# A change to a kernel

A Trainium2 kernel in Tile. Each change is traced through the code before it is run; then its result is given, and at the end why.

## The inputs

From the reference program:

~~~python
D_MODEL = 1024
BATCH = 1
SEQ = 1024
DEPTH = 1
HEAD_DIM = 64
N_HEADS_NA = 8
N_HEADS_DIL = 8
N_HEADS = N_HEADS_NA + N_HEADS_DIL
D_NA = N_HEADS_NA * HEAD_DIM
D_DIL = N_HEADS_DIL * HEAD_DIM
D_MIX = D_NA + D_DIL
D_FF = 2816
GRID_W = 64
NA_KH = 8
NA_KW = 16
NA_COL_BLOCK = 16
NA_COL_SPAN = 32
DIL_PATTERNS = ((128, 1), (512, 4), (2048, 16))
DIL_QBLOCK = 128
T5_BUCKETS = 32
T5_MAX_DIST = 1024
NORM_EPS = 1e-6
MASK_VALUE = -1e30
kernel_name = 'hybrid_na_dilated_macaron_layer'
_drawn_inputs = setup_inputs
def setup_inputs(seed: int = 0) -> dict:
    key = jax.random.key(seed)
    ks = jax.random.split(key, 20)
    def nrm(k, shape, scale):
        return jax.random.normal(k, shape, jnp.float32) * scale
    def gain(k, shape):
        return 1.0 + 0.05 * jax.random.normal(k, shape, jnp.float32)
    return {
        'x': nrm(ks[0], (BATCH, SEQ, D_MODEL), 1.0),
        'ffn1_pre_g': gain(ks[1], (DEPTH, D_MODEL)),
        'ffn1_w_gate': nrm(ks[2], (DEPTH, D_MODEL, D_FF), D_MODEL ** -0.5),
        'ffn1_w_up': nrm(ks[3], (DEPTH, D_MODEL, D_FF), D_MODEL ** -0.5),
        'ffn1_w_down': nrm(ks[4], (DEPTH, D_FF, D_MODEL), D_FF ** -0.5),
        'ffn1_post_g': gain(ks[5], (DEPTH, D_MODEL)),
        'mix_pre_g': gain(ks[6], (DEPTH, D_MODEL)),
        'w_qkv': nrm(ks[7], (DEPTH, D_MODEL, 3 * D_MIX), D_MODEL ** -0.5),
        'na_rel_bias': nrm(ks[8], (DEPTH, N_HEADS_NA, 2 * NA_KH - 1, 2 * NA_KW - 1), 0.5),
        't5_rel_bias': nrm(ks[9], (N_HEADS_DIL, T5_BUCKETS), 0.5),
        'na_out_g': gain(ks[10], (DEPTH, D_NA)),
        'dil_out_g': gain(ks[11], (DEPTH, D_DIL)),
        'w_out': nrm(ks[12], (DEPTH, D_MIX, D_MODEL), D_MIX ** -0.5),
        'mix_post_g': gain(ks[13], (DEPTH, D_MODEL)),
        'ffn2_pre_g': gain(ks[14], (DEPTH, D_MODEL)),
        'ffn2_w_gate': nrm(ks[15], (DEPTH, D_MODEL, D_FF), D_MODEL ** -0.5),
        'ffn2_w_up': nrm(ks[16], (DEPTH, D_MODEL, D_FF), D_MODEL ** -0.5),
        'ffn2_w_down': nrm(ks[17], (DEPTH, D_FF, D_MODEL), D_FF ** -0.5),
        'ffn2_post_g': gain(ks[18], (DEPTH, D_MODEL)),
    }
def setup_inputs(seed=0):
    import zlib
    import numpy as np
    out = dict(_drawn_inputs(seed))
    spreads = {}
    factors = {'ffn2_post_g': 3.675}
    for name, (base, spread) in spreads.items():
        noise = np.random.default_rng([zlib.crc32(name.encode()), seed]).standard_normal(out[name].shape)
        drawn = base * np.exp(spread * noise) if base else spread * noise
        out[name] = jnp.asarray(drawn.astype(out[name].dtype))
    for name, factor in factors.items():
        out[name] = (out[name] * factor).astype(out[name].dtype)
    return out
~~~

## The kernel

This version passes the check below. Parts that the changes do not touch are left out, as marked.

~~~python
from collections import deque
from contextlib import ExitStack
import numpy as np
import concourse.bass as bass
import concourse.tile as tile
from concourse import mybir
from concourse.masks import make_identity
F32 = mybir.dt.float32
F32R = mybir.dt.float32r
I32 = mybir.dt.int32
AF = mybir.ActivationFunctionType
ALU = mybir.AluOpType
PSUM = bass.MemoryType.PSUM
SP, POOL, DVE, ACT = [getattr(mybir.EngineType, e) for e in ("SP", "Pool", "DVE", "Activation")]
SEQ, D, DFF = 1024, 1024, 2816
P, T = 128, 512
# ... lines 17 to 20 left out
NP = 4
# ... lines 22 to 27 left out
class Ctx:
    def __init__(self, tc):
        self.tc, self.nc = tc, tc.nc
        self.todo = deque()
        self.units, self.fillers = deque(), deque()
        self.left, self.rate, self.debt, self.pbs = 0, 0, 0, 0
        self.steps, self.sums = deque(), deque()
    def step(self):
        if self.sums:
            self.sums.popleft()()
        if self.steps:
            self.steps.popleft()()
    def tick(self, n=1):
        for _ in range(min(n, len(self.todo))):
            self.todo.popleft()()
    def flush(self):
        self.tick(len(self.todo))
        while self.steps or self.sums:
            self.step()
    def unit(self, turn, outs):
        self.units.append((turn, outs))
# ... lines 49 to 54 left out
        if len(self.units) >= 5:
            self.units.popleft()[1]()
    def fill(self, n):
        for _ in range(min(n, len(self.fillers))):
            self.fillers.popleft()()
    def behind(self, f, *engines):
        with ExitStack() as st:
            for e in engines:
                st.enter_context(self.tc.issue_after(next(
                    i for i in reversed(self.nc.cur_bb.bb.instructions) if i.engine == e)))
            f()
# ... lines 66 to 78 left out
class Weights:
    def __init__(self, c, srcs):
        self.c, self.srcs, self.raw, self.ready = c, deque(srcs), deque(), deque()
    def fetch(self):
        if self.srcs:
            raw = self.c.wp.tile([P, 1024], F32, tag="raw", name="wraw", bufs=2)
            self.c.nc.sync.dma_start(raw, self.srcs.popleft())
            self.raw.append(raw)
    def split(self):
        for f in self.steps(1):
            f()
    def steps(self, n):
        c, nc = self.c, self.c.nc
        raw = self.raw.popleft()
        hi, lo = [c.wp.tile([P, 1024], F32R, tag=t, name="w" + t, bufs=4) for t in ("hi", "lo")]
        def part(i):
            sl = slice(i * 1024 // n, (i + 1) * 1024 // n)
            nc.scalar.copy(hi[:, sl], raw[:, sl])
            nc.vector.tensor_sub(lo[:, sl], raw[:, sl], hi[:, sl].bitcast(F32))
            if i == n - 1:
                self.ready.append((hi, lo))
                self.fetch()
        return [lambda i=i: part(i) for i in range(n)]
    def next(self):
        return self.ready.popleft()
def rstd_of(c, ss, n, more=None):
    nc, k = c.nc, ss.shape[1]
    h, y, e = [c.small.tile([P, 4], F32, tag=t, name=t)[:, :k] for t in ("v", "y", "e")]
    if more is not None:
        nc.vector.scalar_tensor_tensor(h, ss, 0.5 / n, more, op0=ALU.mult, op1=ALU.add)
# ... lines 109 to 134 left out
def transpose_in(c, x, hi, lo):
    ps = transposed(c, x)
    c.nc.scalar.copy(hi, ps)
    c.nc.vector.tensor_sub(lo, ps, hi.bitcast(F32))
    return ps
class Operand:
# ... lines 141 to 149 left out
    def norm(self, ts, xs):
        n = []
        self.c.behind(lambda: n.extend(self.squares(ts, xs)), ACT)
        self.c.sums.append(lambda: self.scale(*n))
# ... lines 154 to 160 left out
    def scale(self, ts, xs, xns, ss):
        r = rstd_of(self.c, ss[:, :len(ts)], D)
        for i, n in enumerate(zip(ts, xs, xns)):
# ... lines 164 to 166 left out
            else:
                self.c.sums.append(f)
    def tile(self, t, x, xn, r):
        c, nc = self.c, self.c.nc
        c.behind(lambda: nc.vector.scalar_tensor_tensor(xn, x, r, self.gain, op0=ALU.mult, op1=ALU.mult),
                 *((DVE,) if self.tied else ()))
        self.parts[t] = deque(((A11, xn[:, :T]), (A12, xn[:, T:])))
        if t == 4 or t > 4 and c.xn:
            self.early_half(t)
# ... lines 176 to 183 left out
    def put(self, t):
        for i in range(2):
            self.c.steps.append(lambda: self.one(t))
    def one(self, t, later=None):
        c = self.c
        while not self.parts.get(t):
            c.sums.popleft()()
        b, src = self.parts[t].popleft()
        cols = slice(t % 4 * P, t % 4 * P + P)
        if t < 4:
# ... lines 194 to 198 left out
            def keep():
                c.nc.scalar.copy(raw[:, i], ps)
                c.nc.gpsimd.dma_start(self.saved[t][:, i], raw[:, i].rearrange("p k x -> p (k x)"))
            if later is None:
                ps = transposed(c, src)
                if c.xn:
                    c.nc.scalar.copy(hi, ps)
                keep()
                if not c.xn:
                    c.nc.scalar.copy(hi, raw[:, i])
                c.nc.vector.tensor_sub(lo, raw[:, i], hi.bitcast(F32))
            else:
                ps = transpose_in(c, src, hi, lo)
                later.append(keep)
        elif b == A11:
            while self.open == c.deep:
                c.sums.popleft()()
# ... lines 216 to 219 left out
    def left_half(self, t, src):
        c = self.c
        s = c.xp.tile([P, 4, 4, P], F32, tag="s", name="s", bufs=c.deep)
        c.nc.scalar.copy(s[:, 0], transposed(c, src, t > 4))
        self.half[t] = s, self.half[t]
    def right_half(self, t, src, cols):
# ... lines 226 to 229 left out
        def split(b, x):
            hi, lo = [h[:, :, cols] for h in self.x[b]]
            nc.scalar.copy(hi, x)
# ... lines 233 to 244 left out
        c.sums.extend([lambda: (sub(s2, s1, a11), split(S2, s2)), lambda: split(S1, s1),
# ... lines 246 to 261 left out
def spread_gain(c, t, row, one):
    nc = c.nc
    copies = []
    for h in range(2):
# ... lines 266 to 268 left out
        copies.append(lambda sl=sl, ps=ps: nc.scalar.copy(t[:, sl], ps))
# ... lines 270 to 292 left out
def nat_fillers(c, x, part, halves):
    for g in halves:
        ws = []
        for t in range(4):
            acc = []
            for k in (0, 2):
                def filler(g=g, t=t, k=k, ws=ws, acc=acc):
                    ws.extend(() if ws else nat_weights(c))
                    if g != halves[0] and t in (1, 2) and k:
                        c.behind(c.w.split, DVE, ACT)
                    acc.extend(() if acc else [nat_bank(c)])
                    for i in (k, k + 1):
                        nat_mm(c, acc[0], x, t, i, ws, True, True)
                    if k:
                        c.nc.scalar.copy(part[:, t, g * T:(g + 1) * T], acc[0])
                c.fillers.append(filler)
    return ws
class RightSums:
# ... lines 311 to 319 left out
    def steps(self):
        return [lambda: self.load(0)] + [lambda i=i: self.c.behind(lambda: self.sums(i), DVE)
                                                for i in range(len(self.pairs))]
# ... lines 323 to 329 left out
class PairGemm:
    def __init__(self, c, op, srcs, early, sink):
        self.c, self.op, self.srcs, self.early, self.sink = c, op, srcs, early, sink
        self.n, self.raw, self.w, self.kept, self.own, self.before, self.s1 = len(srcs), {}, {}, {}, None, 1, None
    def tied(self, f):
        self.c.behind(f, *self.sink.ties)
# ... lines 336 to 342 left out
    def split(self, raw, tag, pool=None):
        c, nc = self.c, self.c.nc
        hi, lo = [(pool or c.wr).tile(list(raw.shape), F32R, tag=tag + p, name="w" + p) for p in ("hi", "lo")]
        nc.scalar.copy(hi, raw)
# ... lines 347 to 365 left out
    def keep(self, ps, tag):
        s = self.c.sp.tile([P, T], F32, tag=tag, name=tag)
        self.c.nc.scalar.copy(s, ps)
# ... lines 369 to 381 left out
    def ahead(self, begun=(), ready=None, hold=False):
        c, nc = self.c, self.c.nc
        late = None
# ... lines 385 to 387 left out
        for b in range(self.early):
# ... lines 389 to 391 left out
            if b + 1 not in self.w:
                self.c.behind(lambda: self.split_left(b + 1), *(self.sink.late if b else ()))
# ... lines 394 to 398 left out
            if late:
                late()
            def late(tie=(), hold=False, b=b, a=a, w=w):
                s1 = None if b >= len(begun) else a
                if s1 is not None:
                    a = self.bank()
                self.mm(a, w, 1, A12, s1 is None)
                if hold:
                    return lambda: self.sink.first(b, a, True, s1, tie)
                self.sink.first(b, a, True, s1, tie)
            c.tick()
        if ready:
            c.behind(self.begin, DVE, ACT)
        return late((ACT,) if ready else (), hold)
# ... lines 413 to 436 left out
    def begin(self):
        direct, second, sums, *self.more = self.prepare(0)
        direct()
        second()
        self.c.behind(sums, DVE, ACT)
    def begin_rest(self):
        for step in self.more:
# ... lines 444 to 447 left out
    def run(self, final=None):
        c, nc, sp = self.c, self.c.nc, self.c.sp
        last = None
        if self.s1 is None:
            self.load_first()
        for b in range(self.n):
            w, early = self.w.pop(b), b < self.early
            direct, second, sums, rest = self.prepare(b + 1)
            if early:
# ... lines 457 to 464 left out
                if last:
                    last()
# ... lines 467 to 473 left out
                if not b:
                    self.c.behind(direct, DVE)
                    second()
            else:
# ... lines 478 to 480 left out
                if last:
                    last()
# ... lines 483 to 486 left out
                self.sink.first(b, pb, False, s1)
# ... lines 488 to 498 left out
            if final and b == self.n - 1 and self.sink.soon:
                final = final()
                c.behind(lambda: self.sink.second(b, a, u2 if early else None), DVE)
            else:
                self.sink.second(b, a, u2 if early else None)
            def last(b=b, d=d, w=w, u2=u2, c22=c22, rest=rest):
                self.mm(d, w[B22], 1, A22, True)
                c21 = c.cp.tile([P, T], F32, tag="c", name="c21")
                c.behind(lambda: nc.vector.tensor_add(c21, d, u2), *((DVE,) if self.sink.soon and b == self.n - 1 else ()))
                rest()
                self.sink.last(b, c21, c22, final)
# ... lines 510 to 512 left out
        last()
class GatePairs:
    ties, late, deep, soon = (), (), 3, True
# ... lines 516 to 519 left out
    def first(self, b, ps, keep, s1=None, tie=()):
# ... lines 521 to 527 left out
        c.behind(lambda: nc.scalar.activation(sg, ps, AF.Silu), *tie)
# ... lines 529 to 532 left out
    def tile(self):
        return self.c.cp.tile([P, T], F32, tag="g1", name="sg", bufs=3)
# ... lines 535 to 550 left out
    def last(self, b, gate, up, final):
        c, nc = self.c, self.c.nc
        nc.scalar.activation(gate, gate, AF.Silu)
        if b == NF - 1:
            c.behind(final, DVE, ACT)
# ... lines 556 to 569 left out
class Passes:
    def __init__(self, c, n, left, right, take, last=None):
        self.c, self.left, self.right, self.take = c, left, right, take
        self.own = not isinstance(left, Operand)
        groups = [list(range(i, min(i + 4, n))) for i in range(0, n, 4)]
        self.groups = [groups] * 6 + [last or groups]
        self.groups[0] = [groups[0][:2], groups[0][2:]] + groups[1:]
        self.todo = deque((p, g[j:j + 2]) for p in range(7) for g in self.groups[p] for j in range(0, len(g), 2))
        self.ready = deque()
    def fetch(self, w=None, raws=()):
        c, nc = self.c, self.c.nc
        p, ids = self.todo.popleft()
        a, b = PASSES[p]
        m, raws = len(ids), deque(raws)
# ... lines 584 to 586 left out
        for side in range(1 + self.own):
            raw = raws.popleft() if raws else c.pw.tile([P, 2, T], F32, tag="raw", name="praw")
# ... lines 589 to 594 left out
            nc.scalar.copy(hi, raw[:, :m])
            nc.vector.tensor_sub(lo, raw[:, :m], hi.bitcast(F32))
        for j, i in enumerate(ids):
            lhs = [x[:, j, :] for x in w[0]] if self.own else [h[:, i, :] for h in self.left.x[a]]
            self.ready.append((lhs, [x[:, j, :] for x in w[-1]]))
# ... lines 600 to 602 left out
    def run(self, *which, upto=6):
        c = self.c
        for p in which:
# ... lines 606 to 609 left out
            for gi, g in enumerate(groups):
                self.fetched(len(g) + 1, upto)
                ops = [self.ready.popleft() for _ in g]
# ... lines 613 to 632 left out
def combine(c, halves, rows):
    nc = c.nc
    first = c.ha.tile([P, 4, 2, T], F32, tag="ha", name="ha")
    second = c.second = c.hb.tile([P, 4, 2, T], F32, tag="hb", name="hb")
    c11, c12 = first[:, :, 0], first[:, :, 1]
    c21, c22 = second[:, :, 0], second[:, :, 1]
    def take(p, t, ps):
        a = PASSES[p][0]
        if a == A11:
            nc.scalar.copy(c21[:, t], ps)
        elif a == A12:
            nc.scalar.copy(c11[:, t], ps)
# ... lines 645 to 649 left out
        elif a == S4:
            nc.vector.tensor_add(c12[:, t], ps, c21[:, t])
            halves(t, 1, c12[:, t])
            rows(t, first[:, t])
# ... lines 654 to 661 left out
class Finish:
    def __init__(self, c, src, dst, gain, op, last=False):
        self.c, self.src, self.dst, self.gain, self.op, self.last = c, src, dst, gain, op, last
        self.ss = c.small.tile([P, 8, 2], F32, tag="fss", name="fss", bufs=1)
        self.xs = {}
    def half(self, t, g, h):
        sumsq(self.c, h, self.ss[:, t, g:g + 1])
        to = h
        if self.last and t >= 4 and g == 0:
            to = self.part = self.c.xp.tile([P, T], F32, tag="hm", name="hm")
        self.c.nc.vector.tensor_mul(to, h, self.gain[:, g * T:(g + 1) * T])
    def load(self):
# ... lines 674 to 678 left out
        c.behind(lambda: c.nc.scalar.activation(self.q[:, 0:1], c.ident[:, :1], AF.Sqrt), ACT)
    def end(self, t, h):
# ... lines 681 to 687 left out
        for g, queue in enumerate((nc.sync, nc.scalar)):
            sl = slice(g * T, g * T + T)
            nc.vector.scalar_tensor_tensor(x[:, sl], h[:, sl] if g else self.part, r, x[:, sl], op0=ALU.mult, op1=ALU.add)
# ... lines 691 to 699 left out
    def rest(self, ts, h):
# ... lines 701 to 707 left out
        c.sums.extend(wait + [lambda t=t, x=x: add(t, x) for t, x in zip(ts, xs)])
        if self.op is not None:
            c.sums.append(lambda: self.op.norm(ts, xs))
# ... lines 711 to 730 left out
def bias_steps(c, rel, t5, onehot, lncount, cmask):
# ... lines 732 to 735 left out
    def step(turn, f, *args):
        at.setdefault(turn, []).append(lambda: c.behind(lambda: f(*args), POOL))
    def tile(tag, n):
        return c.bp.tile([P, T], F32, tag=tag, name=tag)[:, :n]
# ... lines 740 to 756 left out
    def clear(h):
# ... lines 758 to 760 left out
        nc.gpsimd.dma_start(c.nb[h:h + 4, :, 0].rearrange("h p r e -> p h (r e)"),
# ... lines 762 to 764 left out
    def rows(r):
        r0 = min(max(r - 4, 0), 8)
        nc.gpsimd.dma_start(c.nb[:, r * 8:r * 8 + 8, 0, r0:r0 + 8, :].rearrange("h c r e -> c h (r e)"),
                            stk[:, :, r0 - r + 7:r0 - r + 15, :].rearrange("c h r e -> c h (r e)"))
    def masked(h):
# ... lines 770 to 772 left out
        if h:
            t = got.pop(h - 1)
            nc.gpsimd.tensor_add(t, t, got["mask"])
            nc.gpsimd.dma_start(c.nb[h - 1, :, 1].rearrange("p r e -> p (r e)"), t)
        if h < 8:
            got[h] = tile("lc" if h % 2 else "oh", 384)
            nc.gpsimd.dma_start(got[h], c.nb[h, :, 0].rearrange("p r e -> p (r e)"))
# ... lines 780 to 788 left out
    c.toeplitz = [lambda i=i, q=q: c.behind(lambda: toeplitz(i, q), POOL) for i in range(2) for q in range(4)]
    return at, [lambda h=h: c.behind(lambda: masked(h), POOL) for h in range(9)]
class QKPairs:
    ties, late, deep, soon = (DVE,), (ACT,), 2, False
    def __init__(self, c):
        self.c = c
    def first(self, b, ps, keep, s1=None, tie=()):
# ... lines 796 to 803 left out
    def last(self, b, q, k, final):
        self.put(b, 0, 1, q)
    def put(self, b, kind, h, x):
# ... lines 807 to 809 left out
        strip = kind == 0 and p < NP
        parts = [e[:, 0], e[:, 1]]
        if kind and p >= NP:
# ... lines 813 to 822 left out
        nc.scalar.copy(parts[0], x)
        (nc.gpsimd if strip and h and b == 7 else nc.vector).tensor_sub(parts[1], x, parts[0].bitcast(F32))
        d = c.qk[p][kind]
        if kind and p >= NP:
# ... lines 827 to 834 left out
            nc.gpsimd.dma_start(d[:, :, h * T:(h + 1) * T], e.bitcast(F32))
def load_stack(c, p, hd, pool, bufs):
    nc = c.nc
    st = pool.tile([P, 3, SEQ], F32R, tag="st", name="st", bufs=bufs)
    rows = slice(hd * 64, hd * 64 + 64)
    q, k = c.qk[p]
    to = st.bitcast(F32)
    nc.gpsimd.dma_start(to[:, 0, :], q[rows].rearrange("r j n -> (r j) n"))
    kr = k[rows]
    nc.sync.dma_start(to[:, 1:3, :], bass.AP(tensor=kr.tensor, offset=kr.offset,
                                             ap=[[2 * SEQ, 64], [0, 2], [1, 2 * SEQ]]))
    return st
def by_residue(copy, to, x):
    copy(to.rearrange("p (r t) -> p r t", r=4), x.rearrange("p (t r) -> p r t", r=4))
def by_residue_in_64(copy, to, x):
    copy(to.rearrange("p (u r t) -> p u r t", r=4, t=16), x.rearrange("p (u t r) -> p u r t", r=4, t=16))
def q_by_residue(c, copy, st, pool=None):
    q = (pool or c.op).tile([P, SEQ], F32R, tag="q", name="q", bufs=1 if pool else 2)
    by_residue(copy, q, st[:, 0])
    return q
def softmax_rows(c, ps, bias, s, ex, pout, neg, den):
    c.nc.vector.tensor_tensor_reduce(out=s, in0=ps, in1=bias, scale=-1.0, scalar=3e38,
                                     op0=ALU.add, op1=ALU.min, accum_out=neg)
    c.nc.scalar.activation(pout, ex, AF.Exp, bias=neg, scale=-1.0, accum_out=den)
def transpose_blocks(c, src, n, eng):
    nc = c.nc
    ps = c.pst.tile([P, 4, P], F32, tag="tr", name="ptp")
    for j in range(n):
        nc.tensor.transpose(ps[:, j, :], src[:, j * P:(j + 1) * P], c.ident)
    pt = c.ptp.tile([P, 4, P], F32, tag="pt", name="pt")
    (nc.scalar.copy if eng else nc.vector.tensor_copy)(pt[:, :n], ps[:, :n])
    return pt
class DilPair:
    def __init__(self, c, p, then):
        self.c, self.p, self.pi, self.then = c, p, p - NP, then
        nc, pi = c.nc, self.pi
        vp = c.vp[p % 2]
        self.va = vp.tile([P, 11, P], F32, tag="va", name="va", bufs=1)
        self.vb = vp.tile([P, 4, 2, P], F32, tag="vb", name="vb", bufs=1)
        v = c.v[1][:, pi * P:(pi + 1) * P]
        for j in range(2):
            for ci in range(4):
                nc.sync.dma_start(self.vb[:, ci, j],
                                  v[j * T:j * T + T].rearrange("(u c t) f -> c u t f", c=4, t=16)[ci])
        for u0, n, t0 in ((0, 7, 64), (7, 1, 0), (10, 1, SEQ - P)):
            nc.sync.dma_start(self.va[:, u0:u0 + n], v[t0:t0 + n * P].rearrange("(u t) f -> t u f", t=P))
        for j, t0 in enumerate((P, SEQ - P - 64)):
            nc.gpsimd.memset(self.va[64 - 64 * j:P - 64 * j, 8 + j], 0.0)
            nc.sync.dma_start(self.va[64 * j:64 * j + 64, 8 + j], v[t0:t0 + 64])
    def outputs(self):
        c = self.c
        self.oa = c.op.tile([P, 8, P], F32, tag="oa", name="oa")
        if self.pi:
            self.sa = c.op.tile([P, 8, 4], F32, tag="sa", name="sa")
        self.ob = c.op.tile([P, 8, RW], F32, tag="ob", name="ob")
    def bias(self, hd):
        c, nc = self.c, self.c.nc
        g = c.gp.tile([P, 3, 384], F32, tag="g", name="g")
# ... lines 893 to 914 stand in the diff
                    c.next_pb())]
            else:
                ps = c.pss.tile([P, 2, 256], F32, tag="s", name="sp")
                s = c.pp.tile([P, 2, 256], F32, tag="s", name="s")
                pb = s
            todo, m = [], 192 if (part, quad, un) == (0, 1, 0) else 256
            if m < 256:
                ps, s = [x.rearrange("p a b -> p (a b)")[:, :2 * m].rearrange("p (a b) -> p a b", a=2) for x in (ps, s)]
                pb = s
            for j, blk in enumerate(self.blocks(part, quad, un)):
                out, sj = ps[:, j], s[:, j]
                ex, pj = sj, pb[:, j]
                if part:
                    ci, jh = blk // 2, blk % 2
                    lhs = q[:, blk * P:(blk + 1) * P]
                    keys = [st[:, i, ci * 256:(ci + 1) * 256] for i in (1, 2)]
                    bias = g[:, 1, 128 - 128 * jh:384 - 128 * jh]
                else:
                    k0 = max(blk * P - 64, 0)
                    lhs = st[:, 0, blk * P:(blk + 1) * P]
                    keys = [by_c[:, i, k0 // 64:(k0 + m) // 64] for i in (1, 2)]
                    x0 = k0 - blk * P + 128
                    bias = g[:, 0, x0:x0 + m]
                for i in range(2):
                    nc.tensor.matmul(out if part else out.rearrange("p (u c t) -> p u c t", c=4, t=16), lhs, keys[i],
                                     start=i == 0, stop=i == 1)
                stt, o0 = (self.ob, P) if part else (self.sa, 0)
                at = blk % 2 * 4 + blk // 2 if part else blk
                todo.append((out, bias, sj, ex, pj, stt[:, at, o0 + hd:o0 + hd + 1],
                             stt[:, at, o0 + 2 + hd:o0 + 3 + hd]))
            for args in todo:
                softmax_rows(c, *args)
            pt, on_act = [], un and not first
            c.unit(lambda s=pb, un=un, pt=pt, on_act=on_act, n=m // 64: pt.append(
                       transpose_blocks(c, s.rearrange("p a b -> p (a b)"), n, on_act)),
                   lambda un=un, pt=pt: self.outs(hd, part, quad, un, pt[0], po))
    def blocks(self, part, quad, un):
        return ((quad * 4 + un * 2, quad * 4 + un * 2 + 1) if part else
                (((1, 2), (5, 6)), ((0, 7), (3, 4)))[quad][un])
    def outs(self, hd, part, quad, un, pt, po):
        c, nc = self.c, self.c.nc
        if un == 0:
            po.append(c.pso.tile([P, 4, P], F32, tag="o", name="po"))
        po, f = po[0], slice(hd * 64, hd * 64 + 64)
        if (part, quad, un) == (0, 1, 0):
            nc.tensor.matmul(po[:, 0:4:3, f], pt[:, 1, :], self.va[:, 8:10, f], start=True, stop=False,
                             skip_group_check=True)
            for j in range(2):
                nc.tensor.matmul(po[:, 3 * j, f], pt[:, 2 * j, :], self.va[:, 7 + 3 * j, f], start=False, stop=True,
                                 skip_group_check=True)
        else:
            for j, blk in enumerate(self.blocks(part, quad, un)):
                o = 1 + j if quad and not part else un * 2 + j
                for t in range(2):
                    rhs = self.vb[:, blk // 2, t, :] if part else self.va[:, blk - 1 + t, :]
                    nc.tensor.matmul(po[:, o], pt[:, 2 * j + t, :], rhs, start=t == 0, stop=t == 1)
        if un == 0:
            return
        to = self.oa.rearrange("p (a b) w -> p a b w", a=2)[:, :, 0:4:3, f] if quad else (
            self.oa.rearrange("p (a b) w -> p a b w", a=2)[:, :, 1:3, f])
        got = po[:, :, f]
        if part:
            to = self.ob.rearrange("p (j c) w -> p c j w", j=2)[:, 2 * quad:2 * quad + 2, :, f]
# ... lines 978 to 980 left out
        (nc.scalar.copy if quad else nc.vector.tensor_copy)(to, got)
        if hd and part:
            self.regroup(quad)
        c.tick()
        if (hd, part, quad) == (1, 0, 1):
            c.todo.extend([lambda: None] + [lambda: c.behind(self.merge, DVE, ACT)])
    def regroup(self, quad):
        c, nc, rg = self.c, self.c.nc, self.c.rg[self.pi]
        nc.sync.dma_start(rg.rearrange("(j i c) w -> i j (c w)", j=2, c=4)[:, :, 2 * quad * RW:2 * (quad + 1) * RW],
                          self.ob.rearrange("p (j c) w -> p j (c w)", j=2)[:, :, 2 * quad * RW:2 * (quad + 1) * RW])
        if quad:
# ... lines 992 to 996 left out
    def merge(self):
# ... lines 998 to 1000 left out
        na, nb = sa[:, :, 0:2], obn[:, :, P:P + 2]
        nc.vector.tensor_tensor(mn, na, nb, op=ALU.min)
        nc.vector.tensor_sub(w[:, 0], mn, na)
        nc.vector.tensor_sub(w[:, 1], mn, nb)
# ... lines 1005 to 1020 left out
        def add():
            nc.vector.tensor_add(hv(c.og[1][:, :, self.pi * P:(self.pi + 1) * P]), a4, b4)
        c.todo.extendleft(([self.then] if self.then else []) + [lambda: c.behind(add, DVE), lambda: None,
                          lambda: c.behind(products, POOL)] + ([] if self.then else [lambda: None]))
def na_v(c, p):
    vs = c.vp[0].tile([P, 8, P], F32, tag="v" + "ab"[p % 2], name="vs")
    c.nc.sync.dma_start(vs, c.v[0][:, p * P:(p + 1) * P].rearrange("(p s) f -> p s f", s=8))
    return vs
def store_strips(c, t, h):
    for r in range(2):
        to = c.v[0][(2 * t + r) * 64:(2 * t + r + 1) * 64].rearrange("(c s) f -> s c f", s=8)
        c.nc.gpsimd.dma_start(to, h[r * 64:r * 64 + 64])
def na_bias(c, p, hd):
    nb = c.gp.tile([P, 2, 384], F32, tag="g", name="nb")
    c.nc.sync.dma_start(nb, c.nb[2 * p + hd].rearrange("p i r e -> p i (r e)"))
    return nb
def na_head(c, p, hd, og, vs, st, nb, late, done):
    nc = c.nc
    kv = [st[:, 1 + i].rearrange("p (r w) -> p r w", r=16) for i in range(2)]
    for s in range(8):
        if s == 5:
            late()
        if s % 4 == 0:
            stt = c.at.tile([P, 2, 4], F32, tag="st", name="stt")
            po = []
        u = s % 4
        k0, k1 = max(s - 1, 0), min(s + 2, 8)
        n = k1 - k0
        lhs = st[:, 0, s * P:(s + 1) * P]
        ps = c.pss.tile([P, 512], F32, tag="s", name="sp")
        pv = ps[:, :n * P].rearrange("p (r e) -> p r e", r=16)
        for i in range(2):
            nc.tensor.matmul(pv, lhs, kv[i][:, :, k0 * 8:k1 * 8], start=i == 0, stop=i == 1)
        bias = nb[:, 1 if n == 3 else 0].rearrange("p (r e) -> p r e", r=16)
        e0 = (k0 - (s - 1)) * 8
        sb = c.pp.tile([P, 384], F32, tag="s", name="sb")
        pb = c.next_pb()[:, :384]
        sv = sb[:, :n * P].rearrange("p (r e) -> p r e", r=16)
        softmax_rows(c, pv, bias[:, :, e0:e0 + n * 8], sv, sv.rearrange("p r (d c) -> p r d c", d=n),
                     pb[:, :n * P].rearrange("p (d r c) -> p r d c", d=n, r=16),
                     stt[:, 0, u:u + 1], stt[:, 1, u:u + 1])
        pt = []
        def outs(s=s, u=u, k0=k0, n=n, pt=pt, stt=stt, po=po):
            if u == 0:
                po.append(c.pso.tile([P, 4, P], F32, tag="o", name="po"))
            for j in range(n):
                nc.tensor.matmul(po[0][:, u], pt[0][:, j, :], vs[:, k0 + j, :], start=j == 0, stop=j == n - 1)
            if u < 3:
                if u == 1:
                    c.tick()
                return
            rd = c.at.tile([P, 4], F32, tag="rd", name="rd")
            nc.vector.reciprocal(rd, stt[:, 1])
            f0 = p * P + hd * 64
            nc.vector.tensor_mul(og[:, s - 3:s + 1, f0:f0 + 64], po[0][:, :, hd * 64:hd * 64 + 64],
                                 rd.unsqueeze(2).broadcast_to([P, 4, 64]))
            done(s // 4)
            c.tick()
        c.unit(lambda s=s, n=n, pb=pb, pt=pt: pt.append(transpose_blocks(c, pb, n, s % 2)), outs)
class GroupNorm:
    def __init__(self, c, og, b0, gain, strip, ot, two=True):
        self.c, self.og, self.b0, self.gain, self.strip, self.ot = c, og, b0, gain, strip, ot
        self.ss = c.small.tile([P, 4, 1 + two], F32, tag="gss", name="gss")
    def squares(self, cols, part, which=range(4)):
        c = self.c
        for i in which:
            junk = c.at.tile([P, 512], mybir.dt.bfloat16, tag="junk", name="junk", bufs=1)
            o = self.og[:, self.b0 + i, cols]
            c.nc.scalar.activation(junk[:, :o.shape[-1]], o, AF.Square, accum_out=self.ss[:, i, part:part + 1])
    def fast(self, cols, part):
        nc = self.c.nc
        for i in range(4):
            o = self.og[:, self.b0 + i, cols]
            junk = self.c.at.tile([P, 64], F32, tag="sq", name="sq", bufs=1)
            self.c.behind(lambda: nc.vector.tensor_tensor_reduce(
                out=junk, in0=o, in1=o, scale=1.0, scalar=0.0, op0=ALU.mult, op1=ALU.add,
                accum_out=self.ss[:, i, part:part + 1]), DVE)
# ... lines 1098 to 1102 left out
    def scaled(self, i):
        o = self.og[:, self.b0 + i, :]
        self.c.nc.vector.scalar_tensor_tensor(o, o, self.r[:, i:i + 1], self.gain, op0=ALU.mult, op1=ALU.mult)
    def put(self, i):
        c, nc, b, ot = self.c, self.c.nc, self.b0 + i, self.ot
        o = self.og[:, b, :]
# ... lines 1109 to 1115 left out
        for hf in range(2):
            src = ps[:, :, hf * 64:hf * 64 + 64].rearrange("p k (r c) -> p k r c", r=8)
            hi, lo = [ot[hf][:, j].rearrange("p k (r s c) -> p k r s c", r=8, s=8)[:, :, :, b, :] for j in range(2)]
            nc.scalar.copy(hi, src)
            nc.vector.tensor_sub(lo, src, hi.bitcast(F32))
def layer(tc, a, out):
    nc = tc.nc
    c = Ctx(tc)
    with ExitStack() as ctx:
        def pool(name, bufs, stack=ctx, **kw):
# ... lines 1126 to 1131 left out
        def ordered(*more):
            return tc.manual_schedule(engines={mybir.EngineType.PE, *more})
# ... lines 1134 to 1140 left out
        c.nb = c.dr.tile([8, P, 2, 16, 24], F32, name="nb")
        c.qk = [[c.dr.tile([P, 2, SEQ], F32, name=f"qk{p}_{k}") for k in range(2)] for p in range(8)]
        c.rg = [c.dr.tile([SEQ, RW], F32, name=f"rg{p}") for p in range(NP)]
        c.v = [c.dr.tile([SEQ, 512], F32, name=f"v{g}") for g in range(2)]
# ... lines 1145 to 1160 left out
        def down_sums(w, ts):
            return RightSums(c, [([w[g, i].rearrange("p (j x) -> p j x", j=2) for g in range(2)], ts[i])
                                 for i in range(NPAIR)]).steps()
        def value_sums(w, ts):
            return RightSums(c, [([w[g, i // 2:i // 2 + 3:2, :, i % 2 * T:i % 2 * T + T].rearrange("j p x -> p j x")
                                   for g in range(2)], ts[i]) for i in range(4)]).steps()
        def plan(n, at):
# ... lines 1168 to 1170 left out
            c.todo.extend(turn(at.get(i, ())) for i in range(n))
        def spread(steps, n, skip=0):
            m, n = len(steps), n - skip
            plan(n + skip, {skip + k: steps[m * k // n:m * (k + 1) // n] for k in range(n)})
# ... lines 1175 to 1188 left out
        def ffn(which, op, prep, pg, get, turns, sums, more, post, pre, src, dst, begin=None, tables=()):
# ... lines 1190 to 1214 left out
            for i, f in enumerate(sums):
                tables.setdefault(NF - 1 - len(sums) + i, []).append(f)
            plan(NF, tables)
            prep2, ps = sub(), []
            def final():
# ... lines 1220 to 1222 left out
                ps.append(Passes(c, NPAIR, pg.sink.g, get, None,
# ... lines 1224 to 1247 left out
            steps = more[:1]
            for i, f in enumerate(more[1:]):
                steps += masks[2 * i:2 * i + 2] + [f]
            spread(steps + masks[2 * len(more[1:]):], 62, 12)
            c.todo[7] = lambda f=c.todo[7]: (f(), c.behind(
# ... lines 1253 to 1273 left out
        heads = [(p, hd) for p in QK_ORDER for hd in range(2)]
        pairs, stacks, loaded = {}, deque(), deque()
        stacked, rest = iter(range(16)), iter(heads)
        def load_st():
            i = next(stacked, None)
            if i is not None:
                own = i < 9 and i % 3 == 2
                stacks.append(load_stack(c, *heads[i], c.op if own else c.stk, 1 if own else 2))
        def load_rest():
            p, hd = next(rest, (None, None))
            if p is None:
                return
            if hd == 0:
                pairs[p] = DilPair(c, p, attended if p == 2 * NP - 1 else None) if p >= NP else na_v(c, p)
            loaded.append((pairs[p], stacks.popleft(), pairs[p].bias(hd) if p >= NP else na_bias(c, p, hd)))
# ... lines 1289 to 1291 left out
        def next_head(i):
# ... lines 1293 to 1296 left out
            return loaded.popleft()
        def queued(f):
            c.behind(f, SP, POOL)
# ... lines 1300 to 1303 left out
        with ExitStack() as order:
            order.enter_context(ordered(DVE, ACT))
# ... lines 1306 to 1326 left out
            def begin(pg):
# ... lines 1328 to 1348 left out
                def scaled(r, h, *ts):
                    for t in ts:
# ... lines 1351 to 1353 left out
                        if not h:
                            op0.parts[t] = deque(((A11, xn[t][:, :T]), (A12, xn[t][:, T:])))
                def parts(b):
                    raw = pg.raw.pop(b)
                    w = pg.w[b] = [c.wr.tile(list(raw.shape), F32R, tag="g" + p, name="w" + p) for p in ("hi", "lo")]
                    def hi(i):
                        nc.scalar.copy(w[0][:, i], raw[:, i])
# ... lines 1361 to 1410 left out
                for b in range(3):
                    if b:
                        c.steps.extend(lambda t=t: op0.one(t, *([keeps] if t > 1 else [])) for t in (2 * b - 2, 2 * b - 1))
                    pg.mm(acc[b], pg.w[b], 0, A11, cols=slice(256 if b < 2 else 0, 512))
                    s1.append(pg.save(b, acc[b]))
# ... lines 1416 to 1436 left out
            def vearly(p, t, ps):
                v = c.vt.tile([P, T], F32, tag="v", name="vt")
                nc.scalar.copy(v, ps)
# ... lines 1440 to 1450 left out
            plan(12, {0: [lambda: fin.scale(4, 4), A(4, 5)], 8: [op.second, lambda: c.steps.append(lambda: None), U(4), lambda: queued(pg.start)],
                      9: [lambda: c.behind(lambda: pg.split_left(0), DVE, ACT)], 10: [A(6, 7)]})
# ... lines 1453 to 1456 left out
            plan(8, {0: [U(5)], 1: [lambda: c.sums.append(op.held)], 3: [U(6)], 5: [U(7)]})
# ... lines 1458 to 1470 left out
            c.behind(last_first, ACT)
# ... lines 1472 to 1485 left out
            c.behind(pg.begin, DVE, ACT)
# ... lines 1487 to 1496 left out
            qs = deque()
            def first_bias():
                by_residue_in_64(nc.gpsimd.tensor_copy, loaded[0][2][:, 0], loaded[0][2][:, 2])
            e1 = c.small.tile([P, 1], F32, tag="e1", name="e1", bufs=1)
            plan(8, {2: [lambda: queued(load_st)], 4: [lambda: queued(load_rest)], 5: [lambda: queued(load_st)],
                     6: [lambda: queued(first_bias), lambda: c.behind(lambda: qs.append(
                     q_by_residue(c, nc.scalar.copy, loaded[0][1], ga)), ACT)], 7: [lambda: queued(load_rest),
                     lambda: c.behind(lambda: nc.scalar.activation(e1, c.ident[:, :1], AF.Exp), ACT)]})
            pg.run(lambda: loaded[0][0].begin(*loaded[0][1:]))
            w.close()
            qkv.close()
            s1.close()
        c.wp = pool("wp", 3, s1)
        dil, na = [[[a["wo"][g, i] for i in ii] for g in range(2)] for ii in ((0, 1), (2, 3))]
        c.w = Weights(c, dil[1] + dil[0] + na[1] + na[0] + dil[1] + na[1])
        s7, s3, s4, s5 = sub(), sub(), sub(), sub()
        ogp = pool("og", 1, s3, side="right")
        og = c.og = [ogp.tile([P, 8, 512], F32, name=f"og{g}") for g in range(2)]
        for n, b in (("at", 2), ("pp", 4), ("ptp", 3)):
            setattr(c, n, pool(n, b, s4, side="right"))
            if n == "at":
                c.at.tile([P, 32], F32, tag="edge", name="edge", bufs=1)
        for n, b, st in (("pst", 2, s7), ("pss", 3, s5), ("pso", 2, s5), ("psm", 1, s5)):
            setattr(c, n, pool(n, b, st, space=PSUM))
        xo = {}
        def load_gains():
            gd = xo["gd"] = ga.tile([P, D], F32, tag="q", name="gd")
            nc.sync.dma_start(gd[:, 0:512], a["na_out_g"].broadcast_to([P, 512]))
            nc.sync.dma_start(gd[:, 512:D], a["dil_out_g"].broadcast_to([P, 512]))
        def attended():
            ops.close()
            c.xt = pool("xt2", 1, s1)
            xo["part"] = pool("hs0", 1, s1).tile([P, 4, D], F32, name="hs")
            ot = xo["dil"] = [c.xt.tile([P, 2, 4, T], F32R, tag=f"o{h}", name=f"o{h}") for h in range(2)]
            norms = [GroupNorm(c, og[1], b, xo["gd"][:, 512:], False, ot, False) for b in (0, 4)]
            puts = [lambda i=i, n=n: (i < 3 and n.scaled(i + 1), n.put(i)) for n in norms for i in range(4)]
            squares = [lambda i=i: c.behind(lambda: norms[1].squares(slice(0, 512), 0, (i, i + 1)), ACT) for i in (0, 2)]
            single = [lambda i=i: c.behind(lambda: norms[0].squares(slice(0, 512), 0, (i,)), ACT) for i in range(4)]
            scales = [lambda n=n: c.behind(lambda: n.scale(1), DVE) for n in norms]
            def begin():
                xo["ws"] = nat_fillers(c, ot[0], xo["part"], (1, 0))
                c.rate = len(c.fillers) / (c.left + 2)
            c.todo.extend(single + [scales[0], lambda: None] + puts[:4] + [begin] + squares + [scales[1], lambda: None])
            c.todo.extend(puts[4:])
        def last(quad):
            n = early[quad]
            if quad:
                n.fast(slice(448, 512), 1)
            else:
                c.behind(lambda: n.squares(slice(448, 512), 1), ACT)
                c.todo.append(lambda: c.behind(n.scale, DVE))
        early = []
        def most():
            early.extend(GroupNorm(c, og[0], 4 * quad, xo["gd"][:, :512], True, None) for quad in range(2))
            for n in early:
                for i in (0, 2):
                    c.todo.append(lambda n=n, i=i: c.behind(lambda: n.squares(slice(0, 448), 0, (i, i + 1)), ACT))
            c.tick()
        with ordered():
            ops = sub()
# ... lines 1557 to 1583 stand in the diff
            on = [c.xt.tile([P, 2, 4, T], F32R, tag=f"o{h}", name=f"n{h}") for h in (0, 2)]
            puts = deque()
            for quad, n in enumerate(early):
                n.ot = on
                for i in range(4):
                    if quad and i < 2:
                        puts.append(lambda i=i, n=n: (c.behind(lambda: n.scaled(i + 2), DVE), n.put(i)))
                    elif not quad and i == 0:
                        puts.append(lambda n=n: (n.put(0), c.behind(lambda: early[1].scale(2), DVE)))
                    else:
                        puts.append(lambda i=i, n=n: n.put(i))
        s5.close()
        s6 = sub()
        c.psm = pool("psm", 6, s6, space=PSUM)
        with ordered():
            part, ws, od = [xo[k] for k in ("part", "ws", "dil")]
            held = [nat_bank(c) for _ in range(4)]
            for t in range(4):
                for k in range(4):
                    nat_mm(c, held[t], od[1], t, k, ws, True, False)
                    if 4 * t + k in (2, 3, 5, 6, 9, 10, 12, 13):
                        puts.popleft()()
            c.flush()
            s4.close()
            s3.close()
            s2.close()
            c.xa = pool("xa", 1, side="right")
            prep = sub()
            hs1p = pool("hs1", 1, prep, side="right")
            p2, g3 = prep_pool(prep, [(a["mix_post_g"], "post"), (a["ffn2_pre_g"], "pre")],
                               ("s", "post", "junk", "pre", "x", "x1"))
            left_pool(prep, side="right")
            op = Operand(c, g3, 2)
            pg = gate_pairs(3, op, a["wg2"], a["wu2"], 11)
            pg.own = pool("p0", 1, prep, side="right")
            fin = Finish(c, x1, x2, p2, op)
            hs = [part, hs1p.tile([P, 4, D], F32, name="hs")]
            A = lambda *ts: lambda: fin.rest(ts, lambda t: hs[t // 4][:, t % 4, :])
            G = lambda *ts: lambda: fin.get(*ts)
            G(0, 1, 2, 3)()
            U = lambda t: lambda: op.put(t)
            def sink(h, t, g, ps):
                cols = slice(g * T, (g + 1) * T)
                to = hs[h][:, t, cols]
                if h == 0:
                    nc.vector.tensor_add(to, ps, to)
                    ps = to
                sumsq(c, ps, fin.ss[:, 4 * h + t, g:g + 1])
                nc.vector.tensor_mul(to, ps, p2[:, cols])
                c.tick()
            for g in (1, 0):
                ws = nat_weights(c)
                for t in range(4):
                    acc = nat_bank(c)
                    nat_chain(c, acc, on[0], t, ws, True, True)
                    sink(0, t, g, acc)
                    if t < 2:
                        c.behind(c.w.split, DVE, ACT)
            plan(12, {0: [lambda: fin.scale(0, 4), A(0, 1)], 2: [A(2, 3)], 5: [U(0)], 6: [U(1), lambda: queued(pg.start)], 7: [G(4)],
# ... lines 1643 to 1647 left out
            for t in range(4):
                nat_chain(c, held[t], od[1], t, ws, True, False)
                if t in (1, 2):
                    c.behind(c.w.split, DVE, ACT)
# ... lines 1652 to 1669 left out
def kernel(**inputs):
# ... lines 1671 to 1693 left out
    out = nc.dram_tensor("out_0_dram", (SEQ, D), F32, kind="ExternalOutput").ap()
# ... lines 1695 to 1697 left out
    return r.results[0]["out_0_dram"].reshape(1, SEQ, D)
~~~

## The check

Each version is built for the chip and then run in the instruction-level simulator with its race detector on. The run must end, and the outputs must be finite and agree with the reference within bounds. A version can fail by a data race, a semaphore race, a deadlock, NaN or inf, wrong values, a read of memory that it has not written, or a refusal by the build. The simulator fills memory that was never written with NaN and refuses most reads of bytes that still belong to an earlier tile. Tile gives a tile its slot at its first write; tiles of one tag take their slots in the order in which the code first writes them, while other ready work may be reordered; a deadlock over slots is found when the kernel is built.

## Change 1, to the kernel above

~~~diff
--- before.py
+++ after.py
@@ -893,22 +893,22 @@
         nc.sync.dma_start(g[:, 1:], c.gab[2 * self.pi + hd, :, :, 127:511])
         return g
     def head(self, hd, st, q, g, late, parts=(1, 0), more=(), begun=0):
-        more = deque(more)
+        self.more = deque(more)
         for i, (part, quad) in enumerate((part, quad) for part in parts for quad in range(2)):
-            if (part, quad) == (0, 1):
-                late()
+            if i == 2:
+                self.more.extend(late())
             if i >= begun:
-                self.quad(hd, st, q, g, part, quad, mid=(more, (i + 1) % 2) if more else ())
+                self.quad(hd, st, q, g, part, quad)
     def begin(self, st, g):
         self.sa = self.c.small.tile([P, 8, 4], F32, tag="sa", name="sa", bufs=1)
         self.quad(0, st, None, g, 0, 0, True)
-    def quad(self, hd, st, q, g, part, quad, first=False, mid=()):
+    def quad(self, hd, st, q, g, part, quad, first=False):
         c, nc = self.c, self.c.nc
         po = []
         by_c = st.rearrange("p q (c u t) -> p q u c t", c=4, t=16)
         for un in range(2):
-            if mid and un == mid[1]:
-                c.behind(mid[0].popleft(), DVE, ACT)
+            if not first and self.more:
+                c.behind(self.more.popleft(), DVE, ACT)
             if first:
                 ps, s, pb = [x.rearrange("p (a b) -> p a b", a=2) for x in (
                     c.psm.tile([P, T], F32, tag="mm", name="sp"), c.sp.tile([P, T], F32, tag="s1", name="s"),
@@ -1557,27 +1557,29 @@
             c.op = pool("op", 2, ops)
             c.vp.append(c.op)
             def next_ready():
-                if loaded:
-                    d, st, g = loaded[0]
-                    if isinstance(d, DilPair):
-                        qs.append(q_by_residue(c, nc.gpsimd.tensor_copy, st))
-                        by_residue_in_64(nc.gpsimd.tensor_copy, g[:, 0], g[:, 2])
+                if not loaded or not isinstance(loaded[0][0], DilPair):
+                    return []
+                d, st, g = loaded[0]
+                q = c.op.tile([P, SEQ], F32R, tag="q", name="q", bufs=2)
+                qs.append(q)
+                return [lambda r=r: nc.vector.tensor_copy(q[:, r * 256:(r + 1) * 256], st[:, 0, r:SEQ:4])
+                        for r in range(4)] + [lambda: by_residue_in_64(nc.gpsimd.tensor_copy, g[:, 0], g[:, 2])]
             for p in range(NP, 2 * NP):
                 for hd in range(2):
                     d, st, g = next_head(2 * (p - NP) + hd)
-                    if (p, hd) == (NP + 1, 0):
+                    if (p, hd) == (NP, 1):
                         queued(lambda: [c.w.fetch() for _ in range(2)] + [load_gains()])
                     if hd == 0:
                         d.outputs()
                     d.head(hd, st, qs.popleft(), g, next_ready, (1, 0) if p > NP or hd else (0, 1),
-                           c.w.steps(4) if p > NP + 1 else (), (p, hd) == (NP, 0))
+                           c.w.steps(4) if hd else (), (p, hd) == (NP, 0))
             c.left = 64
             for p in range(NP):
                 for hd in range(2):
                     vs, st, nb = next_head(8 + 2 * p + hd)
                     if (p, hd) == (NP - 1, 1):
                         c.todo.append(most)
-                    na_head(c, p, hd, og[0], vs, st, nb, next_ready, last if (p, hd) == (NP - 1, 1) else lambda q: None)
+                    na_head(c, p, hd, og[0], vs, st, nb, lambda: None, last if (p, hd) == (NP - 1, 1) else lambda q: None)
             c.last_units()
             c.fill(len(c.fillers))
             c.tick(len(c.todo))
~~~

### Trace

1. The diff, hunk by hunk.
 - `head`: the local deque `more` becomes `self.more`. `late()` moves from `(part, quad) == (0, 1)` to `i == 2`, and its returned list is appended to `self.more`. `quad` loses `mid`.
 - `quad`: each `un` trip pops one closure if `not first and self.more`, behind DVE and ACT.
 - `next_ready`: it now returns five closures instead of issuing two Pool copies. It allocates tag "q" in `c.op` (bufs=2) and appends it to `qs`. Four closures are DVE quarter copies; the fifth is the Pool copy `g[:, 0]` from `g[:, 2]`.
 - Driver: the weight fetch and `load_gains` move from head (NP+1, 0) to (NP, 1). `c.w.steps(4)` goes to the `hd` = 1 heads. `na_head` receives `lambda: None`.

2. Quarter copies: do they give the old layout? `by_residue` maps `x.rearrange("p (t r) -> p r t", r=4)` to `"p (r t)"`, so q[r*256 + t] = x[4t + r]. The new line copies `st[:, 0, r:SEQ:4]` (256 elements starting at r, step 4) to `q[:, r * 256:(r + 1) * 256]`, for r = 0 to 3. The results are identical. Both tiles are F32R in SBUF, and the copy has one input, which VectorE may take. The default argument `r=r` binds each value. This closes on the equal index maps.

3. Slots of "q": can they wedge? The next head's q is first written in trip `i == 2` of the current head. The current q is one `c.op` slot (head 0's is in `ga`). The q before that was read only by matmuls that `quad` emits directly, not by the deferred units, so its readers were all emitted in the previous head. With two slots the first write waits only on earlier matmuls. The closing line is `tag="q", name="q", bufs=2`.

4. Weight counts. Before, `p > NP + 1` gave heads (NP+2, 0), (NP+2, 1), (NP+3, 0) and (NP+3, 1): four splits. Now `hd` = 1 for p = NP to NP+3 also gives four, matching `bufs=4` of hi and lo. At (NP, 1), `queued(...)` runs the two fetches at once through `behind`, ahead of the `d.head(...)` argument `c.w.steps(4)`, so `self.raw.popleft()` finds a tile. All four parts must be popped for `self.ready.append` and the refetch: trips i = 0 and i = 1 make 2 + 2 = 4 pops. That drains exactly.

5. `load_gains` moved earlier: `gd` is `ga.tile(..., tag="q")`, sharing its tag with head 0's q, for which `q_by_residue` sets `bufs=1 if pool`. Is that q still needed? Its matmuls belong to head (NP, 0), all emitted before the loop reaches (NP, 1). The DMA waits for matmuls that precede it, and nothing printed makes them wait on it. No cycle shows.

6. Is `loaded` filled at `i == 2`? For head (NP, 0), parts are (0, 1), and the old call came at i = 1, so the new one is later. For the other heads, parts are (1, 0); the old call was at i = 3 and the new one is one quad earlier. The deciding lines of `next_head` (1293 to 1296) are left out; no finding rests on this.

7. Pop count of the appended list. The first head (NP, 0) has `more` = () and begun = 1:
 - i = 0: skipped, since `begin` already did that quad.
 - i = 1: two `un` trips, deque empty, no pops.
 - i = 2: `late()` adds five closures, then the two trips pop r = 0 and r = 1.
 - i = 3: two trips pop r = 2 and r = 3.
 One closure is left: `by_residue_in_64(nc.gpsimd.tensor_copy, g[:, 0], g[:, 2])`. The budget is four pops for five closures.

8. Can anything else run the leftover? `self.more` is a new attribute of `DilPair`, and the changed lines hold all its uses: the assignment and extension in `head`, and the test and pop in `quad`. Left-out lines are unchanged from a version in which `DilPair` never set this attribute. The next head of the same pair starts with `self.more = deque(more)`, which discards the leftover; a new pair is a new object. So the closure is never called.
 An `hd` = 1 head does no better. Its four weight steps take all the slots of i = 0 and 1, then five closures meet the four slots of i = 2 and 3. A middle head, (NP+1, 0), has an empty deque for i = 0 and 1, then the same five against four. The last head, (2*NP-1, 1), is followed by a neighbourhood head, so its `next_ready` returns [] and nothing is lost there.

9. Who else writes `g[:, 0]`? In `bias`, the printed DMA is `nc.sync.dma_start(g[:, 1:], ...)`, which covers planes 1 and 2 of the `[P, 3, 384]` tile. `first_bias` fills plane 0 for `loaded[0]` at that moment, the first dilated head only. In the old code, `next_ready` issued the plane-0 copy at once for each following head. That was the writer for the other seven heads, and it is now lost.

10. Who reads it? In `quad` with part 0, `bias = g[:, 0, x0:x0 + m]` goes as `in1` into `tensor_tensor_reduce` in `softmax_rows`. Head (NP, 1) runs parts (1, 0). Its part-1 quads read `g[:, 1, ...]`, which the DMA wrote. At i = 2, part 0, quad 0, block 1: k0 = 64, m = 256, x0 = 64 - 128 + 128 = 64, so `g[:, 0, 64:320]` is read. No instruction has written those bytes for this tile. They are either memory never written, or bytes of an earlier "g" tile in a reused slot. The number of `gp` buffers is left out, but it only decides which of the two holds.

11. Remaining places. `na_head` loses nothing, since the old `next_ready` did nothing when the next item was not a `DilPair`. A Pool closure issued under `behind(..., DVE, ACT)` would gain edges only for instructions on those two engines. Neither adds a fault.

12. Weighing. The layout, the q slots, the weight counts and the `gd` reuse hold on the printed lines. The lost fifth closure is certain on every schedule, because it is settled by Python counting while the kernel is traced. Head (NP, 1) is expected to read plane 0 of its bias tile with no writer, so the first failure is forecast as a read of unwritten or stale tile memory; any NaN would follow from that read.

Verdict before the run: it reads memory that it has not written, or goes out of bounds (chance of passing: 3 in 100).

### Result

The version read memory that it had not written, or went out of bounds.

~~~text
RuntimeError: Attempt to read data for sbuf tensor g_7439 (id: 933) accessed memory that's potentially conflicting with
  - hb_6182 (line 636, 
~~~

## Trying a fix

Steps 7 to 10 found this: five closures meet four pops. Tensor `g_7439` is the bias tile `name="g"`; its unwritten plane 0 still belongs to `hb_6182`, which `combine` allocates at line 636. That settles step 10's alternative as stale bytes. The message is cut after that line.

~~~diff
--- before.py
+++ after.py
@@ -1563,6 +1563,7 @@
                 q = c.op.tile([P, SEQ], F32R, tag="q", name="q", bufs=2)
                 qs.append(q)
+                by_residue_in_64(nc.gpsimd.tensor_copy, g[:, 0], g[:, 2])
                 return [lambda r=r: nc.vector.tensor_copy(q[:, r * 256:(r + 1) * 256], st[:, 0, r:SEQ:4])
-                        for r in range(4)] + [lambda: by_residue_in_64(nc.gpsimd.tensor_copy, g[:, 0], g[:, 2])]
+                        for r in range(4)]
             for p in range(NP, 2 * NP):
                 for hd in range(2):
~~~

`next_ready` now issues the Pool copy itself, as the kernel did before the change, so plane 0 has a writer ahead of its part 0 readers. Four closures remain for the four pops of `i` = 2 and 3, and the quarter copies stay spread on DVE. The copy depends only on the bias DMA of the next head. The remaining risk is a second fault in the earlier weight fetches or the shared `gd` slot, which the refused read could have hidden. Chance of passing: 85 in 100.

The patched version passed the check.

The run confirms that the patched version passes with four closures for four pops; it was not run on a chip. The patch cures the fault, giving up only the copy's place in the queue. The cause's "settles step 10's alternative" overstates: step 10 offered unwritten memory or an earlier "g" tile, and `hb_6182` comes from `c.hb`, so it is neither. The passing version keeps the earlier weight fetches and the shared `gd` slot, so the refused read hid no fault there that the check finds.

## Why change 1 failed

Here each byte of plane 0 that is read needs a writer for this tile before its read, and a closure writes nothing until it is popped; this follows from the code's counts and the message. Before the change, `next_ready` issued the plane-0 copy itself when `late()` was called, so no count of pops could lose it. A chip would add whatever bytes lay there as bias and give wrong values, though that was not run.

The trace in hindsight. The forecast was right. Step 7 decided it by its count; steps 9 and 10 followed the lost write to the read. Step 10 holds a false claim: it allowed only memory never written or bytes of an earlier "g" tile, and said that the number of `gp` buffers decides between them. The bytes belonged to another pool's tile. The verdict does not depend on which it is. Step 6 left open whether `loaded` is filled in time, because the deciding lines are left out. The reuse of the "q" slots in steps 3 and 5 and the quarter copies' layout in step 2 are retained by the patched version, which passed.

To carry over. When work moves from an immediate call into a queue drained a fixed number of times, count the closures against the pops that come before their results are read and before the queue is discarded, and follow any left over to the bytes that it alone writes.
